# Rescheduling the memory cross-attention front, its score start-up, and the tail of the FFN down projection, with Pool's normalise position moved

A Trainium2 kernel in raw Bass, reviewed for correctness before it was run.

## The reference

~~~python
import jax, jax.numpy as jnp
from jax import lax
import numpy as np
D_MODEL = 1024
BATCH = 1
SEQ = 512
DEPTH = 2
GRID_W = 64
MEM_LEN = 256
EPS = 1e-6
NA_HEADS = 8
NA_HEAD_DIM = 64
NA_WIN_H_MAX = 8
NA_WIN_W = 16
NA_WIDTH = NA_HEADS * NA_HEAD_DIM
MLA_HEADS = 8
MLA_Q_RANK = 384
MLA_KV_RANK = 256
MLA_NOPE = 64
MLA_ROPE = 32
MLA_V = 64
MLA_QK = MLA_NOPE + MLA_ROPE
MLA_WIDTH = MLA_HEADS * MLA_V
MLA_Q_BLOCK = 128
ROPE_BASE = 10000.0
ROPE_AXIS_FREQS = MLA_ROPE // 4
MIX_WIDTH = NA_WIDTH + MLA_WIDTH
IN_COLS = 3 * NA_WIDTH + MLA_Q_RANK + MLA_KV_RANK + MLA_ROPE
MEM_HEADS = 4
MEM_HEAD_DIM = 128
MEM_WIDTH = MEM_HEADS * MEM_HEAD_DIM
D_FF = 2816
CONV_W = 3
kernel_name = "hybrid_natten_mla_memory_convffn_encoder"
def _rmsnorm(x, g):
    xf = x.astype(jnp.float32)
    y = xf * lax.rsqrt(jnp.mean(xf * xf, axis=-1, keepdims=True) + EPS)
    return (y * g.astype(jnp.float32)).astype(x.dtype)
def _rope_tables(seq):
    t = jnp.arange(seq)
    row = (t // GRID_W).astype(jnp.float32)
    col = (t % GRID_W).astype(jnp.float32)
    inv = 1.0 / (ROPE_BASE ** (jnp.arange(ROPE_AXIS_FREQS, dtype=jnp.float32) / ROPE_AXIS_FREQS))
    ang = jnp.concatenate([row[:, None] * inv, col[:, None] * inv], axis=-1)
    return jnp.cos(ang), jnp.sin(ang)
def _rope(x, cos, sin):
    half = x.shape[-1] // 2
    x1, x2 = x[..., :half], x[..., half:]
    c = cos[None, :, None, :].astype(x.dtype)
    s = sin[None, :, None, :].astype(x.dtype)
    return jnp.concatenate([x1 * c - x2 * s, x2 * c + x1 * s], axis=-1)
def _neighbourhood_attention(q, k, v, rpb):
    B, S, H, dh = q.shape
    rows = S // GRID_W
    kh = min(NA_WIN_H_MAX, rows)
    kw = NA_WIN_W
    qg = q.reshape(B, rows, GRID_W, H, dh)
    kg = k.reshape(B, rows, GRID_W, H, dh)
    vg = v.reshape(B, rows, GRID_W, H, dh)
    cq = jnp.arange(GRID_W)
    c0 = jnp.clip(cq - kw // 2, 0, GRID_W - kw)
    col_idx = c0[:, None] + jnp.arange(kw)[None, :]
    dc_idx = col_idx - cq[:, None] + (NA_WIN_W - 1)
    r0 = jnp.clip(jnp.arange(rows) - kh // 2, 0, rows - kh)
    scale = dh ** -0.5
    def row_step(r):
        start = r0[r]
        q_r = lax.dynamic_index_in_dim(qg, r, axis=1, keepdims=False)
        k_band = lax.dynamic_slice_in_dim(kg, start, kh, axis=1)
        v_band = lax.dynamic_slice_in_dim(vg, start, kh, axis=1)
        k_win = k_band[:, :, col_idx]
        v_win = v_band[:, :, col_idx]
        s = jnp.einsum('bqhd,bjqwhd->bhqjw', q_r, k_win).astype(jnp.float32) * scale
        dr_idx = start + jnp.arange(kh) - r + (NA_WIN_H_MAX - 1)
        bias = rpb[:, dr_idx[None, :, None], dc_idx[:, None, :]]
        s = s + bias[None].astype(jnp.float32)
        p = jax.nn.softmax(s.reshape(B, H, GRID_W, kh * kw), axis=-1)
        p = p.reshape(B, H, GRID_W, kh, kw).astype(v.dtype)
        return jnp.einsum('bhqjw,bjqwhd->bqhd', p, v_win)
    o = lax.map(row_step, jnp.arange(rows))
    return o.transpose(1, 0, 2, 3, 4).reshape(B, S, H * dh)
def _dense_attention_blocks(q, k, v):
    B, S, H, dq = q.shape
    dv = v.shape[-1]
    nb = S // MLA_Q_BLOCK
    qb = q.reshape(B, nb, MLA_Q_BLOCK, H, dq).transpose(1, 0, 2, 3, 4)
    scale = dq ** -0.5
    def block(qi):
        s = jnp.einsum('bqhd,bkhd->bhqk', qi, k).astype(jnp.float32) * scale
        p = jax.nn.softmax(s, axis=-1).astype(v.dtype)
        return jnp.einsum('bhqk,bkhd->bqhd', p, v)
    o = lax.map(block, qb)
    return o.transpose(1, 0, 2, 3, 4).reshape(B, S, H * dv)
def _hybrid_mixer(h, cos, sin, w_in, na_q_g, na_k_g, na_rpb, q_lat_g, kv_lat_g,
                  w_uq, w_ukv, mla_q_g, mla_k_g, grp_out_g, w_out):
    B, S, _ = h.shape
    z = h @ w_in
    o1 = NA_WIDTH
    o2 = 2 * NA_WIDTH
    o3 = 3 * NA_WIDTH
    o4 = o3 + MLA_Q_RANK
    o5 = o4 + MLA_KV_RANK
    q_na, k_na, v_na, c_q, c_kv, k_rope = jnp.split(z, [o1, o2, o3, o4, o5], axis=-1)
    q_na = _rmsnorm(q_na.reshape(B, S, NA_HEADS, NA_HEAD_DIM), na_q_g)
    k_na = _rmsnorm(k_na.reshape(B, S, NA_HEADS, NA_HEAD_DIM), na_k_g)
    v_na = v_na.reshape(B, S, NA_HEADS, NA_HEAD_DIM)
    out_a = _neighbourhood_attention(q_na, k_na, v_na, na_rpb)
    q = (_rmsnorm(c_q, q_lat_g) @ w_uq).reshape(B, S, MLA_HEADS, MLA_QK)
    q = _rmsnorm(q, mla_q_g)
    kv = (_rmsnorm(c_kv, kv_lat_g) @ w_ukv).reshape(B, S, MLA_HEADS, MLA_NOPE + MLA_V)
    k_nope, v = kv[..., :MLA_NOPE], kv[..., MLA_NOPE:]
    k_r = jnp.broadcast_to(k_rope[:, :, None, :], (B, S, MLA_HEADS, MLA_ROPE))
    k = _rmsnorm(jnp.concatenate([k_nope, k_r], axis=-1), mla_k_g)
    q = jnp.concatenate([q[..., :MLA_NOPE], _rope(q[..., MLA_NOPE:], cos, sin)], axis=-1)
    k = jnp.concatenate([k[..., :MLA_NOPE], _rope(k[..., MLA_NOPE:], cos, sin)], axis=-1)
    out_b = _dense_attention_blocks(q, k, v)
    out_a = _rmsnorm(out_a, grp_out_g[:NA_WIDTH])
    out_b = _rmsnorm(out_b, grp_out_g[NA_WIDTH:])
    return jnp.concatenate([out_a, out_b], axis=-1) @ w_out
def _memory_cross_attention(h, mem_n, w_q, w_kv, q_g, k_g, w_o):
    B, S, _ = h.shape
    M = mem_n.shape[1]
    q = _rmsnorm((h @ w_q).reshape(B, S, MEM_HEADS, MEM_HEAD_DIM), q_g)
    kv = mem_n @ w_kv
    k = _rmsnorm(kv[..., :MEM_WIDTH].reshape(B, M, MEM_HEADS, MEM_HEAD_DIM), k_g)
    v = kv[..., MEM_WIDTH:].reshape(B, M, MEM_HEADS, MEM_HEAD_DIM)
    s = jnp.einsum('bshd,bmhd->bhsm', q, k).astype(jnp.float32) * (MEM_HEAD_DIM ** -0.5)
    p = jax.nn.softmax(s, axis=-1).astype(v.dtype)
    o = jnp.einsum('bhsm,bmhd->bshd', p, v).reshape(B, S, MEM_WIDTH)
    return o @ w_o
def _conv_ffn(h, w_up, conv_w, conv_b, w_down):
    u = h @ w_up
    up = jnp.pad(u, ((0, 0), (1, 1), (0, 0)))
    u = up[:, :-2] * conv_w[0] + up[:, 1:-1] * conv_w[1] + up[:, 2:] * conv_w[2] + conv_b
    gate, val = u[..., :D_FF], u[..., D_FF:]
    return (jax.nn.silu(gate) * val) @ w_down
def _w(k, shape, fan_in):
    return jax.random.normal(k, shape, jnp.float32) * (fan_in ** -0.5)
def _g(k, shape):
    return 1.0 + 0.02 * jax.random.normal(k, shape, jnp.float32)
def setup_inputs(seed: int = 0) -> dict:
    key = jax.random.key(seed)
    ks = iter(jax.random.split(key, 32))
    L = DEPTH
    return {
        "x": jax.random.normal(next(ks), (BATCH, SEQ, D_MODEL), jnp.float32),
        "mem": jax.random.normal(next(ks), (BATCH, MEM_LEN, D_MODEL), jnp.float32),
        "mix_norm_g": _g(next(ks), (L, D_MODEL)),
        "w_in": _w(next(ks), (L, D_MODEL, IN_COLS), D_MODEL),
        "na_q_g": _g(next(ks), (L, NA_HEAD_DIM)),
        "na_k_g": _g(next(ks), (L, NA_HEAD_DIM)),
        "na_rpb": 0.02 * jax.random.normal(next(ks), (L, NA_HEADS, 2 * NA_WIN_H_MAX - 1, 2 * NA_WIN_W - 1), jnp.float32),
        "q_lat_g": _g(next(ks), (L, MLA_Q_RANK)),
        "kv_lat_g": _g(next(ks), (L, MLA_KV_RANK)),
        "w_uq": _w(next(ks), (L, MLA_Q_RANK, MLA_HEADS * MLA_QK), MLA_Q_RANK),
        "w_ukv": _w(next(ks), (L, MLA_KV_RANK, MLA_HEADS * (MLA_NOPE + MLA_V)), MLA_KV_RANK),
        "mla_q_g": _g(next(ks), (L, MLA_QK)),
        "mla_k_g": _g(next(ks), (L, MLA_QK)),
        "grp_out_g": _g(next(ks), (L, MIX_WIDTH)),
        "w_out": _w(next(ks), (L, MIX_WIDTH, D_MODEL), MIX_WIDTH),
        "mem_norm_g": _g(next(ks), (L, D_MODEL)),
        "mem_tok_norm_g": _g(next(ks), (L, D_MODEL)),
        "mem_w_q": _w(next(ks), (L, D_MODEL, MEM_WIDTH), D_MODEL),
        "mem_w_kv": _w(next(ks), (L, D_MODEL, 2 * MEM_WIDTH), D_MODEL),
        "mem_q_g": _g(next(ks), (L, MEM_HEAD_DIM)),
        "mem_k_g": _g(next(ks), (L, MEM_HEAD_DIM)),
        "mem_w_o": _w(next(ks), (L, MEM_WIDTH, D_MODEL), MEM_WIDTH),
        "ffn_norm_g": _g(next(ks), (L, D_MODEL)),
        "ffn_w_up": _w(next(ks), (L, D_MODEL, 2 * D_FF), D_MODEL),
        "ffn_conv_w": _w(next(ks), (L, CONV_W, 2 * D_FF), CONV_W),
        "ffn_conv_b": 0.02 * jax.random.normal(next(ks), (L, 2 * D_FF), jnp.float32),
        "ffn_w_down": _w(next(ks), (L, D_FF, D_MODEL), D_FF),
    }
def reference(x, mem, mix_norm_g, w_in, na_q_g, na_k_g, na_rpb, q_lat_g, kv_lat_g,
              w_uq, w_ukv, mla_q_g, mla_k_g, grp_out_g, w_out, mem_norm_g,
              mem_tok_norm_g, mem_w_q, mem_w_kv, mem_q_g, mem_k_g, mem_w_o,
              ffn_norm_g, ffn_w_up, ffn_conv_w, ffn_conv_b, ffn_w_down):
    cos, sin = _rope_tables(x.shape[1])
    for l in range(DEPTH):
        h = _rmsnorm(x, mix_norm_g[l])
        x = x + _hybrid_mixer(h, cos, sin, w_in[l], na_q_g[l], na_k_g[l], na_rpb[l],
                              q_lat_g[l], kv_lat_g[l], w_uq[l], w_ukv[l], mla_q_g[l],
                              mla_k_g[l], grp_out_g[l], w_out[l])
        h = _rmsnorm(x, mem_norm_g[l])
        mem_n = _rmsnorm(mem, mem_tok_norm_g[l])
        x = x + _memory_cross_attention(h, mem_n, mem_w_q[l], mem_w_kv[l], mem_q_g[l],
                                        mem_k_g[l], mem_w_o[l])
        h = _rmsnorm(x, ffn_norm_g[l])
        x = x + _conv_ffn(h, ffn_w_up[l], ffn_conv_w[l], ffn_conv_b[l], ffn_w_down[l])
    return x
_drawn_inputs = setup_inputs
def setup_inputs(seed=0):
    import zlib
    import numpy as np
    out = dict(_drawn_inputs(seed))
    spreads = {}
    factors = {'na_q_g': 5.543,
     'na_k_g': 4.835,
     'na_rpb': 5.629,
     'q_lat_g': 5.516,
     'kv_lat_g': 2.904,
     'mla_q_g': 5.724,
     'mla_k_g': 5.662,
     'mem_norm_g': 8.0,
     'mem_tok_norm_g': 8.0,
     'mem_q_g': 8.0,
     'mem_k_g': 8.0,
     'ffn_norm_g': 3.941,
     'ffn_conv_b': 3.518}
    for name, (base, spread) in spreads.items():
        noise = np.random.default_rng([zlib.crc32(name.encode()), seed]).standard_normal(out[name].shape)
        drawn = base * np.exp(spread * noise) if base else spread * noise
        out[name] = __import__('jax').numpy.asarray(drawn.astype(out[name].dtype))
    for name, factor in factors.items():
        out[name] = (out[name] * factor).astype(out[name].dtype)
    return out
~~~

## The kernel before

This version passed the check below.

Parts that the change does not touch are left out, as marked.

~~~python
from contextlib import ExitStack
import numpy as np
import concourse.bass as bass
from concourse import mybir
F32 = mybir.dt.float32
F32R = mybir.dt.float32r
ALU = mybir.AluOpType
ACT = mybir.ActivationFunctionType
AX_X = mybir.AxisListType.X
P = 128
DEPTH = 2
SEQ = 512
D = 1024
MEM = 256
EPS = 1e-6
GRID_W = 64
GRID_H = SEQ // GRID_W
WIN_W = 16
NA_DH = 64
NA_W = 512
RANK_Q, RANK_KV, ROPE = 384, 256, 32
NOPE = 64
QK = NOPE + ROPE
MLA_H = 8
MEM_DH = 128
D_FF = 2816
TT = SEQ // P
KD = D // P
FT = D_FF // P
Z_LAT = RANK_Q + RANK_KV + ROPE
COLS_PER_TILE = P // GRID_H
HALO = GRID_H
BAND = 32
RING = 5
RAW = 3
UNITS_PER_BLOCK = 4
CONSTS = 16 * 5
LN_EXP = "natural_log_exp_and_others"
PC_MIX, PC_MEMN, PC_MTOK, PC_FFN, PC_GRP, PC_QLAT, PC_KVLAT = 0, 8, 16, 24, 32, 40, 43
PC_NAQ, PC_NAK, PC_MLAQ, PC_MLAK, PC_MEMQ, PC_MEMK, PC_MISC = 45, 46, 47, 48, 49, 50, 51
CONV = 2 * FT
PC_B = PC_MISC
PC_W = [PC_B + CONV, PC_B + 2 * CONV, PC_B + 3 * CONV]
PC_ALL = PC_B + 4 * CONV
SC_BANKS, TR_BANKS, O_BANKS, SS_BANK = (0, 1, 2), (4, 5, 3), (6, 7), 6
AHEAD = 3
PROBS = 4
AR_NAQ, AR_NAK, AR_Z, AR_BIAS = 0, 2048, 4096, 6784
AR_MQ, AR_MK = 0, 6784
ARENA = FT * SEQ
def blocks_of(w):
    out = []
    def rows(mat, r0, nk, cols):
        at, pieces = 0, []
        for c0, n in cols:
# ... lines 56 to 77 left out
    for c in range(2):
        for f in range(0, FT, 4):
            rows(w["ffn_w_down"], f * P, min(4, FT - f), [(c * 512, 512)])
    return out
W_IN_CHUNKS = [(1536, 512), (2048, 160), (0, 512), (512, 512), (1024, 512)]
UQ_CHUNKS = [(0, 5), (5, 3)]
NA, MLA, XMEM = "na", "mla", "mem"
UNITS = 230
TOKS = 8
X_ADDS = 4 * 2 * TT
ATTENTION_AT = [(NA, 40), (MLA, 58), (XMEM, 90)]
class Attn:
    def __init__(self, kind):
        self.kind = kind
        self.heads = {NA: 8, MLA: 8, XMEM: 4}[kind]
        self.dh = {NA: NA_DH, MLA: QK, XMEM: MEM_DH}[kind]
        self.scale = 1.0 if kind == NA else float(self.dh) ** -0.5
        self.steps = self.heads * TT
        self.per_tile = 2 if kind == NA else 1
    def score_cols(self, i):
        if self.kind == NA:
            k0, k1 = max(0, P * i - 64), min(SEQ, P * i + 192)
            return k0, k1, k0 - P * (i - 1)
        n = MEM if self.kind == XMEM else SEQ
        return 0, n, 0
    def key_tiles(self, i):
        if self.kind == NA:
            return [(j, j - i + 1) for j in range(max(0, i - 1), min(TT, i + 2))]
        return [(j, j) for j in range((MEM if self.kind == XMEM else SEQ) // P)]
    def pv_plan(self, half):
        if self.kind != NA:
            return [(j, 0, 256) for j, _ in self.key_tiles(0)]
        return [(0, 0, 256), (1, 0, 256), (2, 128, 128)] if half == 0 else \
               [(2, 0, 256), (3, 0, 256), (1, 0, 128)]
def build(nc, A, out):
    es = ExitStack()
    with es:
        def sb(name, shape, dt=F32):
            return es.enter_context(nc.sbuf_tensor(name, shape, dt))
        def sem(name):
            return es.enter_context(nc.semaphore(name))
# ... lines 119 to 159 left out
        ps = es.enter_context(nc.psum_tensor("ps", [P, 8, 512], F32))
# ... lines 161 to 228 left out
        def _(sp):
# ... lines 230 to 241 left out
            for t in range(TT):
                sp.wait_ge(x_added, X_ADDS * DEPTH - TT + t + 1)
                sp.dma_start(out[t], x_tok[:, t, :]).then_inc(stored, 16)
            sp.wait_ge(stored, 16 * TT)
        @block.gpsimd
        def _(pool):
# ... lines 248 to 256 left out
            def normalise(a, base):
                for n in range(a.steps):
# ... lines 259 to 261 left out
                    nc.gpsimd.tensor_scalar(pr, pr, rden[:, n % 4:n % 4 + 1], 1.0, ALU.mult,
                                            ALU.mult).then_inc(p_ready, 1)
                    if a.kind != XMEM and n >= 21 and n % 8 == 5:
                        add_squares(a, (n - 13) // 8)
                if a.kind != XMEM:
                    add_squares(a, 3)
                k["head"] += a.heads
            for l in range(DEPTH):
                for pieces, units, cols in blocks_of(weights(l)):
                    slot = n % RAW
                    landed[slot] += 16 * len(pieces)
                    pool.wait_ge(w_loaded[slot], landed[slot])
                    for j in range(units):
                        r = u % RING
                        for kind, at in ATTENTION_AT:
                            if u % UNITS == at + RING:
                                normalise(Attn(kind), steps)
                                steps += Attn(kind).steps
                        if u >= RING:
                            pool.wait_ge(w_used, u - RING + 1)
                        nc.gpsimd.tensor_scalar(w_hi[:, r, 0:cols], w_raw[:, slot, j, 0:cols], 1.0, 0.0, ALU.mult,
                                                ALU.add).then_inc(w_hi_done, 1)
                        pool.wait_ge(w_hi_done, u + 1)
                        nc.gpsimd.tensor_tensor(w_lo[:, r, 0:cols], w_raw[:, slot, j, 0:cols],
                                                w_hi[:, r, 0:cols].bitcast(F32), ALU.subtract).then_inc(w_split, 1)
                        u += 1
                    n += 1
        @block.tensor
        def _(pe):
            k = dict.fromkeys(("u", "tp", "acc", "xa", "tok", "n", "pv", "head", "ssr", "a", "pairs"), 0)
            def mm3(o, lhs, rhs, start, stop):
                nc.tensor.matmul(o, lhs[0], rhs[0], start=start, stop=False, skip_group_check=True)
                nc.tensor.matmul(o, lhs[0], rhs[1], start=False, stop=False, skip_group_check=True)
                return nc.tensor.matmul(o, lhs[1], rhs[0], start=False, stop=stop, skip_group_check=True)
            def transpose_tile(src, bank, n_in):
                for t in range(n_in):
                    s = src(t)
                    rows = s.shape[1]
                    last = nc.tensor.transpose(ps[0:rows, bank, t * P:(t + 1) * P], s, ident[:, :])
                last.then_inc(tp_ready, 1)
                k["tp"] += 1
            def banks_free():
                if k["acc"]:
                    pe.wait_ge(acc_done, k["acc"])
                if k["xa"]:
                    pe.wait_ge(x_added, k["xa"])
            def norm_phase(low=0):
                if k["acc"]:
                    pe.wait_ge(acc_done, k["acc"] - low)
                if k["xa"]:
                    pe.wait_ge(x_added, k["xa"] - TT)
                for t in range(TT):
                    pe.wait_ge(tok_ready, k["tok"] + t + 1)
                    for f in range(4):
                        last = nc.tensor.transpose(ps[:, 4 + f, t * P:(t + 1) * P], h_tok[:, t, f * P:(f + 1) * P],
                                                   ident[:, :])
                        if t == TT - 1:
                            last.then_inc(tp_ready, 1)
                k["tok"] += TT
                k["tp"] += 4
                for f in range(4, KD):
                    pe.wait_ge(tp_done, k["tp"] - 3)
                    transpose_tile(lambda t: h_tok[:, t, f * P:(f + 1) * P], 4 + f % 4, TT)
            def gemm_by_tile(nk, lhs, bank0):
                for t in range(TT):
                    c = slice(t * P, (t + 1) * P)
                    for kk in range(nk):
                        u = k["u"] + kk
                        if t == 0:
                            pe.wait_ge(w_split, u + 1)
                        hi, lo = lhs(kk)
                        last = mm3(ps[:, bank0 + t, :], (hi[:, c], lo[:, c]),
                                   (w_hi[:, u % RING, :], w_lo[:, u % RING, :]), kk == 0, kk == nk - 1)
                        if t == TT - 1:
                            last.then_inc(w_used, 1)
                        elif kk == nk - 1:
                            last.then_inc(acc_ready, 1)
                k["u"] += nk
                k["xa"] += TT
            def gemm(groups, nk, lhs, width, bank, ready=None, before=None, n_tok=TT, to_x=False, free=None):
                for g in range(groups):
                    if before:
                        before(g)
                    w = width(g)
                    for kk in range(nk):
                        if g == 0 and ready:
                            ready(kk)
                        r = k["u"] % RING
                        pe.wait_ge(w_split, k["u"] + 1)
                        hi, lo = lhs(kk)
                        for t in range(n_tok):
                            if free and kk == 0:
                                pe.wait_ge(*free(t))
                            c = slice(t * P, (t + 1) * P)
                            last = mm3(ps[:, bank(g) + t, 0:w], (hi[:, c], lo[:, c]),
                                       (w_hi[:, r, 0:w], w_lo[:, r, 0:w]), kk == 0, kk == nk - 1)
                            if kk == nk - 1 and t < n_tok - 1:
                                last.then_inc(acc_ready, 1)
                        last.then_inc(w_used, 1)
                        k["u"] += 1
                    k["xa" if to_x else "acc"] += n_tok
            def f_slot(s):
                return f_hi[:, s, :], f_lo[:, s, :]
            def attention(a):
                base, base_pv, base_head = k["n"], k["pv"], k["head"]
                pe.wait_ge(acc_done, k["acc"])
                tp_at = {}
                released = []
                def turn_bank():
                    m = len(released)
# ... lines 372 to 374 left out
                def operands(g, which):
                    if which == "k" and a.kind == XMEM:
                        return
                    bank = turn_bank()
                    src = {NA: (na_q, na_k), MLA: (mla_q, mla_k), XMEM: (xm_q, None)}[a.kind][which == "k"]
                    w = QK if a.kind == MLA else P
                    transpose_tile(lambda t: src[:, t, g * w:(g + 1) * w], bank, TT)
                    released.append((tp_done, k["tp"]))
                    tp_at[g] = k["tp"]
                def qk_rows(h):
                    return (64 * (h % 2), 64 * (h % 2) + 64) if a.kind == NA else (0, a.dh)
                def scores(n):
# ... lines 387 to 401 left out
                    if a.kind == NA:
                        kind = 0 if i == 0 else 2 if i == TT - 1 else 1
                        last = nc.tensor.matmul(o, ident_r[:, :], mask[:, kind, at - 64:at - 64 + k1 - k0],
                                                start=False, stop=True, skip_group_check=True)
                    last.then_inc(sc_ready, 1)
                def turn(n):
                    h, i = divmod(n, TT)
                    pe.wait_ge(p_ready, base + n + 1)
                    bank = turn_bank()
                    released.append((pt_done, base + n + 1))
                    for m, (j, at) in enumerate(a.key_tiles(i)):
                        last = nc.tensor.transpose(ps[:, bank, m * P:(m + 1) * P],
                                                   prob[:, n % PROBS, at * P:(at + 1) * P], ident[:, :])
                    last.then_inc(pt_ready, 1)
                def value_lhs(h, j):
                    if a.kind == XMEM:
                        return v_hi[:, j, h * P:(h + 1) * P], v_lo[:, j, h * P:(h + 1) * P]
                    c = slice((h // 2) * P, (h // 2) * P + P)
                    return v_hi[:, j, c], v_lo[:, j, c]
                def values(hf):
                    h, half = divmod(hf, 2)
                    pe.wait_ge(pt_done, base + 2 * (hf + 1))
                    if half == 0 and h >= 2:
                        pe.wait_ge(o_done, base_head + h - 1)
                    plan = a.pv_plan(half)
                    for m, (j, c0, nn) in enumerate(plan):
                        pc = slice(c0, c0 + nn)
                        last = mm3(ps[:, O_BANKS[h % 2], half * 256 + c0:half * 256 + c0 + nn], value_lhs(h, j),
                                   (pt_hi[:, hf % 2, j, pc], pt_lo[:, hf % 2, j, pc]),
                                   m == 0, m == len(plan) - 1)
                    last.then_inc(pv_ready, 1)
                groups = a.heads // a.per_tile
                spread = TT * a.per_tile
                operands(0, "q")
                operands(0, "k")
                yield
                banks_free()
                for n in range(AHEAD):
                    scores(n)
                operands(1, "q")
                operands(1, "k")
                for n in range(a.steps):
                    if n + AHEAD < a.steps:
                        scores(n + AHEAD)
                    g, at = divmod(n + AHEAD, spread)
                    if at < 2 and 1 < g + 1 < groups:
                        operands(g + 1, "q" if at == 0 else "k")
                    turn(n)
                    if n >= 3 and n % 2 == 1:
                        values((n - 3) // 2)
                values(a.steps // 2 - 1)
# ... lines 453 to 464 left out
            def heads_done(a, kk):
                pe.wait_ge(o_done, k["head"] - a.heads + (kk + 1) * (1 if a.kind == XMEM else 2))
            def each_tp(first):
                return lambda kk: pe.wait_ge(tp_done, first + kk + 1)
            def all_tp(g):
                if g == 1:
                    pe.wait_ge(tp_done, k["tp"])
            pe.wait_ge(const_loaded, CONSTS)
            for l in range(DEPTH):
                tp0 = k["tp"]
                norm_phase()
                def bank_turn(g):
                    all_tp(g)
                    if g >= 2:
                        pe.wait_ge(acc_done, k["acc"] - TT)
                gemm(4, KD, f_slot, lambda g: W_IN_CHUNKS[g][1], lambda g: 4 * (g % 2), ready=each_tp(tp0),
                     before=bank_turn)
                na = Attn(NA)
                na_part = attention(na)
                def beside_values(kk):
                    if kk == 3 and l == 0:
                        pe.wait_ge(acc_done, k["acc"])
                        k["tok"] += 2
                        pe.wait_ge(tok_ready, k["tok"])
                        for f in range(KD):
                            if f >= 4:
                                pe.wait_ge(tp_done, k["tp"] - 3)
                            transpose_tile(lambda t: mem_tok[:, t, f * P:(f + 1) * P], 4 + f % 4, 2)
                    if kk == 5:
                        pe.wait_ge(tp_done, k["tp"])
                        k["tok"] += 3
                        pe.wait_ge(tok_ready, k["tok"])
                        next(na_part)
                gemm(1, KD, f_slot, lambda g: 512, lambda g: 0, ready=beside_values,
                     before=lambda g: pe.wait_ge(acc_done, k["acc"] - TT))
                run_to_end(na_part)
                tp0 = k["tp"]
                for f in range(5):
                    if f >= 3:
                        pe.wait_ge(tp_done, k["tp"] - 2)
                    transpose_tile(lambda t: z_lat[:, t, f * P:(f + 1) * P], SC_BANKS[f % 3], TT)
                square_sums()
# ... lines 507 to 511 left out
                gemm(1, 3, lat, lambda g: UQ_CHUNKS[0][1] * QK, lambda g: 4, free=left,
                     ready=lambda kk: pe.wait_ge(tp_done, tp_all - 4 + kk))
                pe.wait_ge(tp_done, tp_all)
                gemm(1, 3, lat, lambda g: UQ_CHUNKS[1][1] * QK, lambda g: 0)
# ... lines 516 to 523 left out
                def beside_out(kk):
                    if kk == 3:
                        k["tok"] += 2
                        pe.wait_ge(tok_ready, k["tok"])
                        next(mla_part)
                gemm(1, 4, out, lambda g: 512, lambda g: 0, to_x=True, ready=beside_out,
                     free=lambda t: (acc_done, acc0 + 2 * TT + t + 1))
                run_to_end(mla_part)
                def mla_ready(kk):
                    if kk == 3:
                        square_sums()
                    heads_done(a, kk)
                gemm(1, 4, out, lambda g: 512, lambda g: 0, to_x=True, ready=mla_ready)
                pe.wait_ge(ss_read, k["ssr"])
                gemm(1, 4, out, lambda g: 512, lambda g: 4, to_x=True)
                k["tok"] += 1
                pe.wait_ge(tok_ready, k["tok"])
                pe.wait_ge(x_added, k["xa"] - TT)
                mem_slot = lambda kk: (mem_op(pt_hi)[:, kk, :], mem_op(pt_lo)[:, kk, :])
                gemm(1, KD, mem_slot, lambda g: 512, lambda g: 0, n_tok=2)
                tp0, acc0 = k["tp"], k["acc"]
                pe.wait_ge(x_added, k["xa"])
                norm_phase(low=2)
                gemm(1, KD, f_slot, lambda g: 512, lambda g: 0, ready=each_tp(tp0),
                     free=lambda t: (acc_done, acc0 - 1 + min(t, 1)))
                pe.wait_ge(tp_done, k["tp"])
                a = Attn(XMEM)
                mem_part = attention(a)
                def beside_mem_values(kk):
                    if kk == 1:
                        k["tok"] += 1
                        pe.wait_ge(tok_ready, k["tok"])
                    if kk in (1, 4):
                        pe.wait_ge(tp_done, k["tp"])
                        for h in (0, 1) if kk == 1 else (2, 3):
                            transpose_tile(lambda t: xm_k[:, t, h * P:(h + 1) * P], 4 + h % 2, 2)
                    if kk == 6:
                        pe.wait_ge(tp_done, k["tp"])
                        k["tok"] += 1
                        pe.wait_ge(tok_ready, k["tok"])
                        next(mem_part)
                gemm(1, KD, mem_slot, lambda g: 512, lambda g: 6, n_tok=2, ready=beside_mem_values)
                run_to_end(mem_part)
                heads_done(a, a.heads - 1)
                gemm(1, 4, out, lambda g: 512, lambda g: 4, to_x=True)
                gemm_by_tile(4, out, 0)
                tp0 = k["tp"]
                norm_phase()
                for g in range(FT // 2):
                    half = 4 * (g % 2)
                    all_tp(g)
                    if g >= 2:
                        pe.wait_ge(acc_done, k["acc"] - 4)
                    for kk in range(KD):
                        if g == 0:
                            pe.wait_ge(tp_done, tp0 + kk + 1)
                        r = k["u"] % RING
                        pe.wait_ge(w_split, k["u"] + 1)
                        for m, c in enumerate((0, 2, 1, 3)):
                            cc = slice(c * P, (c + 1) * P)
                            last = mm3(ps[:, half + m, :], (w_hi[:, r, cc], w_lo[:, r, cc]), f_slot(kk),
                                       kk == 0, kk == KD - 1)
                            if kk == KD - 1 and m < 3:
                                last.then_inc(acc_ready, 1)
                        last.then_inc(w_used, 1)
                        k["u"] += 1
                    k["acc"] += 4
                a0 = k["a"]
                def down_slot(kk):
                    s = (k["a"] - a0) % 4
                    k["a"] += 1
                    pe.wait_ge(a_split, k["a"])
                    return pt_slot(pt_hi, s), pt_slot(pt_lo, s)
                gemm(2, FT, down_slot, lambda g: 512, lambda g: 4 - 4 * g,
                     before=lambda g: pe.wait_ge(acc_done, k["acc"] - 4 + 4 * g), to_x=True)
        def wait_acc(e, k, t, n_tok=TT):
            if t < n_tok - 1:
                k["ar"] += 1
                e.wait_ge(acc_ready, k["ar"])
            else:
                e.wait_ge(w_used, k["u"])
        def gain(l, c, r0=0, r1=P):
            return pcol[r0:r1, l, c:c + 1]
        def p_dst(a, n):
# ... lines 608 to 611 left out
        def _(ac):
            k = dict.fromkeys(("u", "ar", "tp", "x", "sum", "n", "pv", "head", "pairs", "a", "aread", "step", "acc", "cg"), 0)
            def link(ins):
                k["step"] += 1
# ... lines 616 to 636 left out
                                         scale=-0.5).then_inc(norm_ready, 1)
                if c == 0:
                    link(nc.scalar.activation(x_mean[:, :], ss[:, 0:TT], ACT.Identity, bias=eps_c[:, :],
                                              scale=1.0 / D))
            def x_norm(c):
                def wait(t):
                    ac.wait_ge(x_added, k["x"] + t + 1)
                x_squares(c, wait)
                k["x"] += TT
            def x_out(l, col, fs=range(KD)):
                for f in fs:
                    tp_out(f_hi[:, f, :], 4 + f % 4, gain(l, col + f), P, SEQ)
            def tp_out(dst, bank, g, rows, width):
                k["tp"] += 1
                ac.wait_ge(tp_ready, k["tp"])
                nc.scalar.activation(dst, ps[0:rows, bank, 0:width], ACT.Copy, scale=g).then_inc(tp_hi, 1)
            def head_norm(bank0, nh, dh, w, n_tok=TT):
                def square(t):
                    wait_acc(ac, k, t, n_tok)
                    nc.scalar.activation(sq[:, t % 2, 0:w], ps[:, bank0 + t, 0:w], ACT.Square,
                                         bias=zero_c[:, :]).then_inc(acc_act, 1)
                def inverse(t):
# ... lines 659 to 662 left out
                square(0)
                for t in range(n_tok):
                    if t + 1 < n_tok:
                        square(t + 1)
                    inverse(t)
            def value_hi(bank0, n_tok=TT):
                for t in range(n_tok):
                    wait_acc(ac, k, t, n_tok)
                    nc.scalar.activation(v_hi[:, t, :], ps[:, bank0 + t, :], ACT.Copy).then_inc(acc_act, 1)
            def skip_acc(n_tok=TT):
                k["ar"] += n_tok - 1
            def attention(a, l):
# ... lines 675 to 697 left out
                def prob_hi(n):
                    hf = n // 2
                    ac.wait_ge(pt_ready, base + n + 1)
                    if hf >= 2:
                        ac.wait_ge(pv_ready, base_pv + hf - 1)
                    s, j0, nj, c0 = p_dst(a, n)
                    nc.scalar.activation(pt_hi[:, s, j0:j0 + nj, c0:c0 + P],
# ... lines 705 to 771 left out
            for l in range(DEPTH):
# ... lines 773 to 827 left out
                k["x"] += 2 * TT
                run_to_end(attention(Attn(MLA), l))
                group_rms(1)
                for f in range(KD):
                    last = nc.scalar.activation(mem_op(pt_hi)[:, f, :], mem_t[:, f, :], ACT.Copy,
                                                scale=gain(l, PC_MTOK + f))
                last.then_inc(mem_hi, 1)
                k["u"] += 2 * 4
                skip_acc()
                skip_acc()
                x_norm(0)
                x_norm(1)
                ac.wait_ge(tok_ready, (l + 1) * (3 * TT + TOKS) + 2 - TT - 2)
                x_out(l, PC_MEMN, range(2))
                k["u"] += KD
                head_norm(0, 4, MEM_DH, 512, n_tok=2)
                x_out(l, PC_MEMN, range(2, KD))
                k["u"] += KD
                head_norm(0, 4, MEM_DH, 512)
                for h in range(4):
                    tp_out(km_hi[:, h, :], 4 + h % 2, gain(l, PC_MEMK), P, MEM)
                mem_part = attention(Attn(XMEM), l)
                next(mem_part)
                k["u"] += KD
                value_hi(6, n_tok=2)
                run_to_end(mem_part)
                k["u"] += 2 * 4
# ... lines 855 to 857 left out
                x_norm(1)
                x_out(l, PC_FFN)
                def take(f):
                    for m, (u, c, ch) in enumerate(((ugate, prob, f), (uval, sq, FT + f))):
# ... lines 862 to 866 left out
                        nc.scalar.activation(c[:, f % 2, :], src, ACT.Identity, bias=gain(l, PC_B + ch),
                                             scale=gain(l, PC_W[1] + ch)).then_inc(acc_done, 1)
                def silu(f):
                    ac.wait_ge(conv_gate, k["a"] + f + 1)
                    nc.scalar.activation(prob[:, f % 2, :], prob[:, f % 2, :], ACT.Silu,
                                         bias=zero_c[:, :]).then_inc(silu_ready, 1)
                def act_hi(j):
                    if j >= 4:
                        ac.wait_ge(w_used, up_end + j - 3)
                    nc.scalar.activation(pt_slot(pt_hi, j % 4), act[:, j % FT, :], ACT.Copy).then_inc(a_hi, 1)
                up_end = k["u"] + FT // 2 * KD
                for f in range(FT):
# ... lines 879 to 902 left out
        def _(ve):
            k = dict.fromkeys(("u", "ar", "tp", "tph", "norm", "aact", "n", "pv", "head", "a", "ah", "tok", "step", "ssr"), 0)
            def link(ins):
                k["step"] += 1
                ins.then_inc(dve_step, 1)
                ve.wait_ge(dve_step, k["step"])
            def x_norm():
                for t in range(TT):
                    k["norm"] += 1
                    ve.wait_ge(norm_ready, k["norm"])
                    last = nc.vector.tensor_scalar(h_tok[:, t, :], x_tok[:, t, :], rstd[:, t:t + 1], None, ALU.mult)
                    last.then_inc(tok_ready, 1)
                k["tok"] += TT
            def x_out(l, col, fs=range(KD)):
                for f in fs:
                    tp_out(f_hi[:, f, :], f_lo[:, f, :], 4 + f % 4, gain(l, col + f), P, SEQ)
            def tp_out(hi, lo, bank, g, rows, width):
                k["tp"] += 1
                k["tph"] += 1
                ve.wait_ge(tp_hi, k["tph"])
                nc.vector.scalar_tensor_tensor(lo, ps[0:rows, bank, 0:width], g, hi.bitcast(F32),
                                               ALU.mult, ALU.subtract).then_inc(tp_done, 1)
            def head_norm(bank0, dst_of, nh, dh, n_tok=TT, after=None):
                def reduce(t):
                    k["aact"] += 1
# ... lines 928 to 931 left out
                def scale(t):
# ... lines 933 to 935 left out
                    last = nc.vector.tensor_tensor(dst_of(t).rearrange("p (h d) -> p h d", d=dh),
                                                   ps[:, bank0 + t, 0:nh * dh].rearrange("p (h d) -> p h d", d=dh),
                                                   r, ALU.mult)
                    last.then_inc(acc_done, 1)
                    if after:
                        ve.wait_ge(acc_done, acc_count[0] + 1)
                        after(t)
                    acc_count[0] += 1
# ... lines 944 to 949 left out
            def rotate(dst, src, l, w, t, nh):
# ... lines 951 to 956 left out
                return nc.vector.tensor_tensor(dst, rtmp[:, 0, 0:nh, :], rtmp[:, 1, 0:nh, :], ALU.add)
            def value_lo(bank0, n_tok=TT):
                for t in range(n_tok):
                    k["aact"] += 1
                    ve.wait_ge(acc_act, k["aact"])
                    nc.vector.tensor_tensor(v_lo[:, t, :], ps[:, bank0 + t, :], v_hi[:, t, :].bitcast(F32),
                                            ALU.subtract).then_inc(acc_done, 1)
                    acc_count[0] += 1
            def add_to_x(c, bank0, scale=None):
                for t in range(TT):
                    wait_acc(ve, k, t)
# ... lines 968 to 971 left out
                    else:
                        last = nc.vector.scalar_tensor_tensor(xs, src, scale[:, t:t + 1], xs, ALU.mult, ALU.add)
                    last.then_inc(x_added, 1)
            def attention(a, l):
                base, base_pv, base_head = k["n"], k["pv"], k["head"]
# ... lines 977 to 989 left out
                def maximum(n):
# ... lines 991 to 1002 left out
                    else:
                        link(nc.vector.tensor_reduce(mx[:, c], src, AX_X, ALU.max))
                    nc.vector.tensor_scalar(nmx[:, c], mx[:, c], -a.scale, None, ALU.mult).then_inc(mx_ready, 1)
                def inverse(n):
                    ve.wait_ge(ex_ready, base + n + 1)
# ... lines 1008 to 1059 left out
            def set_ready(sem, value):
                ve.wait_ge(acc_done, value)
                nc.vector.memset(flag[:, :], 0.0).then_inc(sem, 1)
            def tables():
# ... lines 1064 to 1085 left out
            for l in range(DEPTH):
# ... lines 1087 to 1094 left out
                for g, (c0, w) in enumerate(((0, 512), (512, 160))):
                    k["u"] += KD
                    for t in range(TT):
                        wait_acc(ve, k, t)
                        nc.vector.tensor_copy(z_lat[:, t, c0:c0 + w], ps[:, 4 * g + t, 0:w]).then_inc(acc_done, 1)
                        acc_count[0] += 1
                set_ready(z_copied, acc_count[0])
# ... lines 1102 to 1117 left out
                if l == 0:
                    for f in range(KD):
                        k["tp"] += 1
                        ve.wait_ge(tp_ready, k["tp"])
                        nc.vector.tensor_copy(mem_t[:, f, :], ps[:, 4 + f % 4, 0:MEM]).then_inc(tp_done, 1)
                na_part = attention(Attn(NA), l)
# ... lines 1124 to 1145 left out
                for g in range(2):
# ... lines 1147 to 1162 left out
                    for t in range(TT):
# ... lines 1164 to 1172 left out
                        nc.vector.tensor_tensor(kd[:, :, 0:NOPE], kv[:, :, 0:NOPE], r.to_broadcast([P, 4, NOPE]),
                                                ALU.mult).then_inc(acc_done, 1)
                        acc_count[0] += 1
                set_ready(tok_ready, acc_count[0])
                mla_part = attention(Attn(MLA), l)
                next(mla_part)
                k["u"] += 4
# ... lines 1180 to 1185 left out
                ve.wait_ge(mem_hi, l + 1)
                for f in range(KD):
                    last = nc.vector.scalar_tensor_tensor(mem_op(pt_lo)[:, f, :], mem_t[:, f, :],
                                                          gain(l, PC_MTOK + f), mem_op(pt_hi)[:, f, :].bitcast(F32),
                                                          ALU.mult, ALU.subtract)
                last.then_inc(tok_ready, 1)
                k["u"] += 4
                add_to_x(1, 4, rg[:, 1, :])
                x_norm()
                x_out(l, PC_MEMN, range(2))
                k["u"] += KD
                k["ar"] += 1
                head_norm(0, lambda t: xm_k[:, t, :], 4, MEM_DH, n_tok=2)
                set_ready(tok_ready, acc_count[0])
                x_out(l, PC_MEMN, range(2, KD))
                k["u"] += KD
                k["ar"] += TT - 1
                head_norm(0, lambda t: xm_q[:, t, :], 4, MEM_DH)
                set_ready(tok_ready, acc_count[0])
                for h in range(4):
                    tp_out(km_hi[:, h, :], km_lo[:, h, :], 4 + h % 2, gain(l, PC_MEMK), P, MEM)
                mem_part = attention(Attn(XMEM), l)
                next(mem_part)
                k["u"] += KD
                k["ar"] += 1
                value_lo(6, n_tok=2)
                run_to_end(mem_part)
                for c in range(2):
                    k["u"] += 4
                    add_to_x(c, 4 - 4 * c)
                x_norm()
                x_out(l, PC_FFN)
                def conv(u, c, s, ch):
                    nc.vector.tensor_copy(u[:, s, 1:HALO], u[:, s, SEQ:SEQ + HALO - 1])
# ... lines 1220 to 1224 left out
                def act_lo(j):
                    k["ah"] += 1
                    ve.wait_ge(a_hi, k["ah"])
                    nc.vector.tensor_tensor(pt_slot(pt_lo, j % 4), act[:, j % FT, :],
                                            pt_slot(pt_hi, j % 4).bitcast(F32), ALU.subtract).then_inc(a_split, 1)
                for f in range(FT):
                    s = f % 2
                    if f == FT - 5:
                        for j in range(4):
                            act_lo(j)
                    ve.wait_ge(acc_done, acc_count[0] + 1)
                    conv(ugate, prob, s, f).then_inc(conv_gate, 1)
                    ve.wait_ge(acc_done, acc_count[0] + 2)
                    acc_count[0] += 2
                    link(conv(uval, sq, s, FT + f))
# ... lines 1240 to 1253 left out
def kernel(**inputs):
# ... lines 1255 to 1306 left out
    for n, a in given.items():
        a = np.ascontiguousarray(a)
        arrays[n + "_dram"] = a
        aps[n] = nc.dram_tensor(n + "_dram", a.shape, mybir.dt.from_np(a.dtype), kind="ExternalInput").ap()
    out = nc.dram_tensor("out_dram", (TT, P, D), F32, kind="ExternalOutput").ap()
# ... lines 1312 to 1315 left out
~~~

## The change

The change fills TensorE stalls around the memory block and the end of each layer. The memory-key product moves to PSUM banks 2 and 3, and the norm transposes for the memory queries now run inside it; scores start before the memory values have left banks 6 and 7. Pool starts normalising the memory attention three weight units earlier. The second down-projection half runs its last four weight units tile by tile, so residual adds can start while later tiles are still accumulating.

~~~diff
--- before.py
+++ after.py
@@ -84,9 +84,9 @@
 NA, MLA, XMEM = "na", "mla", "mem"
 UNITS = 230
 TOKS = 8
 X_ADDS = 4 * 2 * TT
-ATTENTION_AT = [(NA, 40), (MLA, 58), (XMEM, 90)]
+ATTENTION_AT = [(NA, 40 + RING), (MLA, 58 + RING), (XMEM, 90 + 2)]
 class Attn:
     def __init__(self, kind):
         self.kind = kind
         self.heads = {NA: 8, MLA: 8, XMEM: 4}[kind]
@@ -273,9 +273,9 @@
                     pool.wait_ge(w_loaded[slot], landed[slot])
                     for j in range(units):
                         r = u % RING
                         for kind, at in ATTENTION_AT:
-                            if u % UNITS == at + RING:
+                            if u % UNITS == at:
                                 normalise(Attn(kind), steps)
                                 steps += Attn(kind).steps
                         if u >= RING:
                             pool.wait_ge(w_used, u - RING + 1)
@@ -299,16 +299,11 @@
                     rows = s.shape[1]
                     last = nc.tensor.transpose(ps[0:rows, bank, t * P:(t + 1) * P], s, ident[:, :])
                 last.then_inc(tp_ready, 1)
                 k["tp"] += 1
-            def banks_free():
+            def norm_first():
                 if k["acc"]:
                     pe.wait_ge(acc_done, k["acc"])
-                if k["xa"]:
-                    pe.wait_ge(x_added, k["xa"])
-            def norm_phase(low=0):
-                if k["acc"]:
-                    pe.wait_ge(acc_done, k["acc"] - low)
                 if k["xa"]:
                     pe.wait_ge(x_added, k["xa"] - TT)
                 for t in range(TT):
                     pe.wait_ge(tok_ready, k["tok"] + t + 1)
@@ -318,28 +313,35 @@
                         if t == TT - 1:
                             last.then_inc(tp_ready, 1)
                 k["tok"] += TT
                 k["tp"] += 4
+            def norm_rest():
                 for f in range(4, KD):
                     pe.wait_ge(tp_done, k["tp"] - 3)
                     transpose_tile(lambda t: h_tok[:, t, f * P:(f + 1) * P], 4 + f % 4, TT)
-            def gemm_by_tile(nk, lhs, bank0):
+            def norm_phase():
+                norm_first()
+                norm_rest()
+            def gemm_by_tile(nk, lhs, bank0, begins=True, ready=None):
                 for t in range(TT):
                     c = slice(t * P, (t + 1) * P)
                     for kk in range(nk):
                         u = k["u"] + kk
                         if t == 0:
+                            if ready:
+                                ready(kk)
                             pe.wait_ge(w_split, u + 1)
                         hi, lo = lhs(kk)
                         last = mm3(ps[:, bank0 + t, :], (hi[:, c], lo[:, c]),
-                                   (w_hi[:, u % RING, :], w_lo[:, u % RING, :]), kk == 0, kk == nk - 1)
+                                   (w_hi[:, u % RING, :], w_lo[:, u % RING, :]), begins and kk == 0, kk == nk - 1)
                         if t == TT - 1:
                             last.then_inc(w_used, 1)
                         elif kk == nk - 1:
                             last.then_inc(acc_ready, 1)
                 k["u"] += nk
                 k["xa"] += TT
-            def gemm(groups, nk, lhs, width, bank, ready=None, before=None, n_tok=TT, to_x=False, free=None):
+            def gemm(groups, nk, lhs, width, bank, ready=None, before=None, n_tok=TT, to_x=False, free=None,
+                     ends=True):
                 for g in range(groups):
                     if before:
                         before(g)
                     w = width(g)
@@ -353,14 +355,15 @@
                             if free and kk == 0:
                                 pe.wait_ge(*free(t))
                             c = slice(t * P, (t + 1) * P)
                             last = mm3(ps[:, bank(g) + t, 0:w], (hi[:, c], lo[:, c]),
-                                       (w_hi[:, r, 0:w], w_lo[:, r, 0:w]), kk == 0, kk == nk - 1)
-                            if kk == nk - 1 and t < n_tok - 1:
+                                       (w_hi[:, r, 0:w], w_lo[:, r, 0:w]), kk == 0, ends and kk == nk - 1)
+                            if ends and kk == nk - 1 and t < n_tok - 1:
                                 last.then_inc(acc_ready, 1)
                         last.then_inc(w_used, 1)
                         k["u"] += 1
-                    k["xa" if to_x else "acc"] += n_tok
+                    if ends:
+                        k["xa" if to_x else "acc"] += n_tok
             def f_slot(s):
                 return f_hi[:, s, :], f_lo[:, s, :]
             def attention(a):
                 base, base_pv, base_head = k["n"], k["pv"], k["head"]
@@ -419,8 +422,10 @@
                     c = slice((h // 2) * P, (h // 2) * P + P)
                     return v_hi[:, j, c], v_lo[:, j, c]
                 def values(hf):
                     h, half = divmod(hf, 2)
+                    if hf == 0:
+                        pe.wait_ge(acc_done, k["acc"])
                     pe.wait_ge(pt_done, base + 2 * (hf + 1))
                     if half == 0 and h >= 2:
                         pe.wait_ge(o_done, base_head + h - 1)
                     plan = a.pv_plan(half)
@@ -434,9 +439,11 @@
                 spread = TT * a.per_tile
                 operands(0, "q")
                 operands(0, "k")
                 yield
-                banks_free()
+                pe.wait_ge(acc_done, k["acc"] - (2 if a.kind == XMEM else 0))
+                if k["xa"]:
+                    pe.wait_ge(x_added, k["xa"])
                 for n in range(AHEAD):
                     scores(n)
                 operands(1, "q")
                 operands(1, "k")
@@ -539,14 +546,19 @@
                 k["tok"] += 1
                 pe.wait_ge(tok_ready, k["tok"])
                 pe.wait_ge(x_added, k["xa"] - TT)
                 mem_slot = lambda kk: (mem_op(pt_hi)[:, kk, :], mem_op(pt_lo)[:, kk, :])
-                gemm(1, KD, mem_slot, lambda g: 512, lambda g: 0, n_tok=2)
-                tp0, acc0 = k["tp"], k["acc"]
-                pe.wait_ge(x_added, k["xa"])
-                norm_phase(low=2)
+                tp0 = k["tp"]
+                def beside_mem_keys(kk):
+                    if kk == 4:
+                        pe.wait_ge(x_added, k["xa"])
+                        norm_first()
+                    if kk == 6:
+                        norm_rest()
+                gemm(1, KD, mem_slot, lambda g: 512, lambda g: 2, n_tok=2, ready=beside_mem_keys)
+                acc0 = k["acc"]
                 gemm(1, KD, f_slot, lambda g: 512, lambda g: 0, ready=each_tp(tp0),
-                     free=lambda t: (acc_done, acc0 - 1 + min(t, 1)))
+                     free=lambda t: (acc_done, acc0 - 2 + max(t - 1, 0)))
                 pe.wait_ge(tp_done, k["tp"])
                 a = Attn(XMEM)
                 mem_part = attention(a)
                 def beside_mem_values(kk):
@@ -588,15 +600,17 @@
                         last.then_inc(w_used, 1)
                         k["u"] += 1
                     k["acc"] += 4
                 a0 = k["a"]
-                def down_slot(kk):
-                    s = (k["a"] - a0) % 4
-                    k["a"] += 1
-                    pe.wait_ge(a_split, k["a"])
-                    return pt_slot(pt_hi, s), pt_slot(pt_lo, s)
-                gemm(2, FT, down_slot, lambda g: 512, lambda g: 4 - 4 * g,
-                     before=lambda g: pe.wait_ge(acc_done, k["acc"] - 4 + 4 * g), to_x=True)
+                down = lambda j: (pt_slot(pt_hi, j % 4), pt_slot(pt_lo, j % 4))
+                split = lambda j: pe.wait_ge(a_split, a0 + j + 1)
+                gemm(1, FT, down, lambda g: 512, lambda g: 4, to_x=True, ready=split,
+                     before=lambda g: pe.wait_ge(acc_done, k["acc"] - 4))
+                gemm(1, FT - 4, lambda kk: down(FT + kk), lambda g: 512, lambda g: 0, to_x=True,
+                     ready=lambda kk: split(FT + kk), before=lambda g: pe.wait_ge(acc_done, k["acc"]), ends=False)
+                gemm_by_tile(4, lambda kk: down(2 * FT - 4 + kk), 0, begins=False,
+                             ready=lambda kk: split(2 * FT - 4 + kk))
+                k["a"] += 2 * FT
         def wait_acc(e, k, t, n_tok=TT):
             if t < n_tok - 1:
                 k["ar"] += 1
                 e.wait_ge(acc_ready, k["ar"])
@@ -642,10 +656,10 @@
                 def wait(t):
                     ac.wait_ge(x_added, k["x"] + t + 1)
                 x_squares(c, wait)
                 k["x"] += TT
-            def x_out(l, col, fs=range(KD)):
-                for f in fs:
+            def x_out(l, col):
+                for f in range(KD):
                     tp_out(f_hi[:, f, :], 4 + f % 4, gain(l, col + f), P, SEQ)
             def tp_out(dst, bank, g, rows, width):
                 k["tp"] += 1
                 ac.wait_ge(tp_ready, k["tp"])
@@ -837,12 +851,11 @@
                 skip_acc()
                 x_norm(0)
                 x_norm(1)
                 ac.wait_ge(tok_ready, (l + 1) * (3 * TT + TOKS) + 2 - TT - 2)
-                x_out(l, PC_MEMN, range(2))
+                x_out(l, PC_MEMN)
                 k["u"] += KD
-                head_norm(0, 4, MEM_DH, 512, n_tok=2)
-                x_out(l, PC_MEMN, range(2, KD))
+                head_norm(2, 4, MEM_DH, 512, n_tok=2)
                 k["u"] += KD
                 head_norm(0, 4, MEM_DH, 512)
                 for h in range(4):
                     tp_out(km_hi[:, h, :], 4 + h % 2, gain(l, PC_MEMK), P, MEM)
@@ -912,10 +925,10 @@
                     ve.wait_ge(norm_ready, k["norm"])
                     last = nc.vector.tensor_scalar(h_tok[:, t, :], x_tok[:, t, :], rstd[:, t:t + 1], None, ALU.mult)
                     last.then_inc(tok_ready, 1)
                 k["tok"] += TT
-            def x_out(l, col, fs=range(KD)):
-                for f in fs:
+            def x_out(l, col):
+                for f in range(KD):
                     tp_out(f_hi[:, f, :], f_lo[:, f, :], 4 + f % 4, gain(l, col + f), P, SEQ)
             def tp_out(hi, lo, bank, g, rows, width):
                 k["tp"] += 1
                 k["tph"] += 1
@@ -1191,14 +1204,13 @@
                 last.then_inc(tok_ready, 1)
                 k["u"] += 4
                 add_to_x(1, 4, rg[:, 1, :])
                 x_norm()
-                x_out(l, PC_MEMN, range(2))
+                x_out(l, PC_MEMN)
                 k["u"] += KD
                 k["ar"] += 1
-                head_norm(0, lambda t: xm_k[:, t, :], 4, MEM_DH, n_tok=2)
+                head_norm(2, lambda t: xm_k[:, t, :], 4, MEM_DH, n_tok=2)
                 set_ready(tok_ready, acc_count[0])
-                x_out(l, PC_MEMN, range(2, KD))
                 k["u"] += KD
                 k["ar"] += TT - 1
                 head_norm(0, lambda t: xm_q[:, t, :], 4, MEM_DH)
                 set_ready(tok_ready, acc_count[0])
~~~

## The check

The check is the build for the chip, then a run in the instruction-level simulator with its race detector on. The run must end, and the outputs must be finite and agree with the reference within bounds. The ways it can end:

A. it passes
B. a data race: two accesses to the same memory (SBUF, PSUM or DRAM) that nothing orders, a PSUM bank conflict among them
C. a semaphore race: a wait that different increments can meet, or an increment or clear that is not ordered with a wait and can change what the wait sees
D. deadlock or hang: instructions wait on each other for ever, whether the build finds the cycle, the simulator stops, or the run times out
E. NaN or inf turns up in an output or on the way
F. wrong values: finite, but they differ from the reference by more than the check allows
G. a read of memory that was never written or still holds another tile's data, or an access out of bounds
H. the build refuses the kernel: no space, an operand or instruction that the hardware rules do not allow, or a check of the builder such as low-precision accumulation
I. the chip stops the program with an error

## The review, before the run

**Units and Pool.** One layer uses 40 (w_in) + 10 (uq, ukv) + 16 (w_out) + 24 (mem k, q, v) + 8 (mem out) + 88 (up) + 44 (down) = 230 units.
- NA and MLA keep their positions, 45 and 63. XMEM moves from 95 to 92.
- Memory values use units 82–89. Before normalising, Pool has split unit 91, which needs `w_used` ≥ 87, reached inside the value product.
- Attention needs nothing past unit 89. The output product has 90 and 91 ready, and 92 follows the normalise. No cycle.

**Memory keys in banks 2 and 3.**
- The last readers of these banks were the chunk 0 residual adds, covered by `pe.wait_ge(x_added, k["xa"] - TT)`.
- At kk 4 the PE waits for all of `x_added` before transposing into banks 4–7. `k["acc"]` does not yet include the keys, so `norm_first` does not wait on its own product.
- At kk 6 `norm_rest` waits on `tp_done`. ACT and DVE now run all eight `x_out` steps before the key `head_norm`, so those releases do not depend on the key product finishing.
- `tok_ready` order on DVE (mem low 1, x_norm 4, keys 1, queries 1) matches the PE's increments. ACT's constant gives 16 in layer 0, which is 4+2+3+2+1+4.
- `f_hi`/`f_lo` are now written during the key product, which reads `pt_hi`/`pt_lo`. The FFN already holds `f_slot` operands while filling `pt_slot`, so they do not alias.

**Query product.** `acc0` now includes the two key evictions. `acc0 - 2 + max(t - 1, 0)` gives acc0-2, acc0-2, acc0-1, acc0 for banks 0–3. Banks 2 and 3 wait for exactly key tiles 0 and 1.

**Back-to-back head norms on ACT.** `x_out` no longer separates the key and query norms, so reuse of `sq` and the small reciprocal buffer needs an ordering. Query `acc_ready` is raised at kk 7. The PE waited for acc0 at kk 0, t 3, so both key scales on DVE are finished first. Closed.

**Early scores.**
- For XMEM the wait drops to `k["acc"] - 2`. The two missing evictions are in banks 6 and 7.
- Scores use banks 0–2 and turns use 4, 5, 3. Only `values` writes 6 and 7 or reads the memory values in `v_hi`/`v_lo`, and hf 0 now waits for the full `acc_done`.
- ACT overwrites the memory operand in `pt_hi` only after `pt_ready`, which follows the value product on the PE.
- ACT and DVE evict the values before the post-yield attention work, so the later PE wait can be met. For NA and MLA the extra wait is redundant.

**Down projection.**
- 22 + 18 + 4 units. `start` is set only at kk 0 of the 18-unit part; the tail has `begins=False` and stops at its kk 3. Each bank accumulates in the same order as before.
- `ends=False` suppresses `acc_ready` and the `xa` count. The tail raises 3 `acc_ready`, 4 `w_used` and 4 `xa`, the old totals.
- The tail holds four ring slots of five. Its last unit U+3 needs `w_used` ≥ U-1, already reached.
- It also holds all four `pt_slot`s, j = 40–43. `act_hi(43)` waits for `up_end + 40`, the end of unit 39, which precedes the tail. No deadlock.
- `lhs` is now called once per tile, and it no longer counts. `a_split` is awaited at t 0, and `k["a"] += 2 * FT` matches.
- DVE reads bank t while the PE writes later banks.

**Build.** No visible caller of `banks_free`, `low=` or `fs` remains. Operand shapes and dtypes are unchanged.

**Least trust.** The memory-key/query overlap, because buffers in the omitted lines (`xm_k`, the norm scratch) could share storage. The previous version already overlapped the key norm with `h_tok` transposes, which rules out the likeliest aliasing.

A 88%, B 4%, C 1.5%, D 3%, E 0.5%, F 1.5%, G 0.5%, H 0.8%, I 0.2%.

Forecast: A.

## The result

The version passed the check.

## Why

The change holds because each overlap it adds keeps a semaphore count covering the bank or slot that is reused. The earlier version passed the same check. No run with a part left out is shown, so every "slip" below is worked from the code and marked not run.

**Key product with transposes inside it.**
- The product fills banks 2 and 3 after `pe.wait_ge(x_added, k["xa"] - TT)`, which covers the last residual adds that read banks 0 to 3.
- At kk 4 the full `x_added` wait frees banks 4 to 7 for `norm_first`. `k["acc"]` does not yet count the keys, so PE does not wait on its own unfinished product.
- At kk 6 `norm_rest` needs `tp_done` from ACT and DVE. Both now run `x_out(l, PC_MEMN)` in full before the key `head_norm`.
- Slip (not run): with the old split, DVE's third `x_out` step follows its key `head_norm`. PE's transpose for f = 6 waits, inside the key product, for that third `tp_done`. DVE's `head_norm` waits for the key product to end, so both would stop.
- `tp0` is taken before the product. Taken after it, `each_tp(tp0)` would ask for eight transposes too many and hang (not run).

**Query product.** `acc0 - 2 + max(t - 1, 0)` asks for acc0-2, acc0-2, acc0-1 and acc0. Banks 2 and 3 therefore wait for exactly key tiles 0 and 1. `head_norm(2, ...)` was changed on both ACT and DVE. A bank left at 0 on either side would have read banks that do not hold the keys, with nothing ordering those reads against the query product's writes to banks 0 and 1 (not run).

**Early scores.** The `k["acc"] - 2` wait leaves out only the two value evictions, in banks 6 and 7. Scores use banks 0 to 2 and turns use 4, 5 and 3. `values` writes 6 and 7 and reads `v_hi`/`v_lo`, and its first call waits for `k["acc"]` in full. ACT and DVE evict the values before `run_to_end(mem_part)`, so that wait can be met. Without the new wait in `values`, no printed wait of PE would count those evictions before bank 6 is overwritten or `v_lo` is read. The order would then rest on DVE's attention work, which `values` waits on through other counts, coming after its evictions in program order (not run).

**Pool position.** Memory values use units 82 to 89 of 230.
- Before normalising at 92, Pool splits unit 91, which needs `w_used` ≥ 87, reached inside the value product.
- The workable range is 90 to 95. At 89 the value product would wait for a unit that Pool splits only after normalising. At 96 Pool would first have to split unit 95, which needs unit 90 used, and unit 90 belongs to the output product after the attention (neither run).

**Down tail.** 18 + 4 units replace 22.
- Only kk 0 of the 18-unit part sets `start`, and `begins=False` keeps the tail adding to the same bank. By the PSUM page of the Trainium skill, a matmul without the first flag adds where the written bit is set.
- The tail releases no unit until its last tile. Its last unit, 229, needs `w_used` ≥ 225, and units 0 to 225 are used before the tail.
- `act_hi(43)` needs 40 down units used, exactly the number before the tail. A five-unit tail would deadlock on `pt_slot` (not run).
- `lhs` is now called once per tile. The old `down_slot` would have counted again at tile 1 and waited for a 45th `a_split`, which does not come in that layer (not run).
- `acc_ready`, `w_used` and `x_added` keep their old totals.

**Not settled.** Several buffer declarations and parts of the ACT and DVE programs are left out, so storage sharing rests on the pass itself. No timing is shown, so whether the stalls shrank is unknown.

## On a chip

The pass covers ordering and values in the simulator; no chip run is shown. The argument uses `tp_ready` and `pt_ready` as proof that earlier PE instructions have finished reading, which rests on the TensorE page of the Trainium skill, where matmuls complete in program order.

## The review in hindsight

The forecast was right, and the steps that decided it were counts. These were unit 91 needing `w_used` ≥ 87, `act_hi(43)` needing the end of down unit 39, and banks 2 and 3 waiting for acc0-1 and acc0. It also tied the reordered `x_out` to the transposes inside the key product, which is one edit whose absence would hang.

One loose step lies in the "least trust" paragraph. It leaned on the earlier version to rule out sharing between `xm_k` and `h_tok`. The earlier order forced only the f = 6 and 7 transposes to come after the key norm and left others, such as f = 4 and 5, unordered with it. The f = 0 and 1 transposes were already ordered before it, so that argument covered part of `h_tok`. The new order closes it outright: DVE writes `xm_k` only after all eight `x_out` steps, and each of those follows the transposes of `h_tok` it reads. Some of the 4% on B could have gone on printed lines.

## What to carry to other kernels

When a phase is moved inside another product, list every semaphore it waits on and check that no engine raises it only after that same product ends. When tiles are finished one at a time over a held set of operands, count the held set against every ring involved, since the smallest one sets the limit. When a wait is loosened by a constant, name the banks those increments stand for and find the later wait that still covers them before their first reuse.
